# A change to a kernel

A Trainium2 kernel in raw Bass. Each change is traced through the code before it is run; then its result is given, and at the end why.

## The inputs

From the reference program:

~~~python
D_MODEL = 1024
BATCH = 1
SEQ = 256
DEPTH = 2
GRID_W = 64
CTX_LEN = 256
HEAD_DIM = 64
ATT_WIDTH = D_MODEL // 2
ML_WIDTH = D_MODEL // 4
POOL_WIDTH = D_MODEL - ATT_WIDTH - ML_WIDTH
MIX_WIDTH = ATT_WIDTH + ML_WIDTH + POOL_WIDTH
ATT_HEADS = ATT_WIDTH // HEAD_DIM
ATT_KV_HEADS = ATT_HEADS // 4
KV_WIDTH = ATT_KV_HEADS * HEAD_DIM
ML_HEADS = ML_WIDTH // HEAD_DIM
POOL_WINDOWS = (2, 4, 8, 16)
POOL_GROUPS = len(POOL_WINDOWS)
POOL_GROUP_DIM = POOL_WIDTH // POOL_GROUPS
N_GATES = 4 * ML_HEADS
IN_SPLITS = (ATT_WIDTH, KV_WIDTH, KV_WIDTH, ML_WIDTH, ML_WIDTH, ML_WIDTH, ML_WIDTH, N_GATES, POOL_WIDTH)
IN_WIDTH = sum(IN_SPLITS)
IN_OFFSETS = tuple(int(o) for o in np.cumsum(IN_SPLITS)[:-1])
D_FF = -(-8 * D_MODEL // (3 * 256)) * 256
Q_BLOCK = 128
CHUNK = 128
ROPE_THETA = 10000.0
EPS = 1e-6
F32 = jnp.float32
DEPTH_2 = 1
NORM_EPS = 1e-6
D_FF_2 = 2816
ATTN_HEAD_DIM = 64
ATTN_HEADS_PER_GROUP = 4
ATTN_GROUPS = ((128, 1), (512, 4), (2048, 16))
def setup_inputs(seed=0):
    out = dict(first_inputs(seed))
    for name, value in second_inputs(seed + 1).items():
        if name != "x":
            out[name + "_2"] = value
    return out
def setup_inputs(seed=0):
    import zlib
    import numpy as np
    out = dict(_drawn_inputs(seed))
    spreads = {}
    factors = {'q_norm': 8.0,
     'k_norm': 8.0,
     'ml_norm': 7.679,
     'gate_bias_2': 4.885,
     'rwkv_w2_2': 8.0,
     'rwkv_a0_2': 4.299,
     'rwkv_a2_2': 4.651,
     'rwkv_k_k_2': 5.367,
     'rwkv_k_a_2': 3.812,
     'rwkv_ln_w_2': 4.188,
     'rwkv_ln_b_2': 8.0,
     'ffn2_norm_2': 3.095}
    for name, (base, spread) in spreads.items():
        noise = np.random.default_rng([zlib.crc32(name.encode()), seed]).standard_normal(out[name].shape)
        drawn = base * np.exp(spread * noise) if base else spread * noise
        out[name] = jnp.asarray(drawn.astype(out[name].dtype))
    for name, factor in factors.items():
        out[name] = (out[name] * factor).astype(out[name].dtype)
    return out
~~~

## The kernel

This version passes the check below. Parts that the changes do not touch are left out, as marked.

~~~python
from contextlib import ExitStack
import numpy as np
import concourse.bass as bass
from concourse import mybir
F32 = mybir.dt.float32
ALU = mybir.AluOpType
ACT = mybir.ActivationFunctionType
AX = mybir.AxisListType.X
P = 128
D = 1024
KT = D // P
T = 256
TA = 2 * T
# ... lines 14 to 26 left out
AQ, MQ, MO, MK, AK, FM_TILES = 0, 4, 6, 8, 10, 11
MV, MG, AV, PP, TM = 0, 256, 272, 400, 656
RR, RK, RV, RL, R_TILES = 0, 8, 16, 24, 27
def constant_table():
# ... lines 31 to 69 left out
    for qt in range(2):
        nk = (qt + 1) * P
# ... lines 72 to 77 left out
    for g, w in enumerate(POOL_WINDOWS):
        lo, hi = np.maximum(t - w // 2, 0), np.minimum(t + w // 2, T)
# ... lines 80 to 125 left out
PAR_AT, PAR_N = column_map([(f"{n}{l}", k) for l in range(DEPTH) for n, k in PAR1] + PAR2)
# ... lines 127 to 135 left out
for _n, _k, _ in PHASES:
# ... lines 137 to 139 left out
class Chain:
    def __init__(self, eng, sem):
        self.eng, self.sem, self.n, self.reg = eng, sem, 0, None
    def __call__(self, ins):
        ins.then_inc(self.sem, 1)
        self.n += 1
        self.eng.wait_ge(self.sem, self.n if self.reg is None else self.reg + self.n)
# ... lines 147 to 170 left out
def build(nc, dram, out):
    ctx = ExitStack()
    with ctx:
        def sb(name, *shape):
            return ctx.enter_context(nc.sbuf_tensor(name, [P, *shape], F32))
        def sem(name):
            return ctx.enter_context(nc.semaphore(name))
        xT = sb("xT", KT, TA)
        hT = sb("hT", KT, TA)
# ... lines 180 to 187 left out
        ps = ctx.enter_context(nc.psum_tensor("ps", [P, 8, 512], F32))
        def K(name):
            at, n = CONST_AT[name]
            return const[:, at:at + n]
        def C(name, j=0, n=1, rows=slice(0, P)):
            at, _ = PAR_AT[name]
# ... lines 194 to 202 left out
        proj = a(FM_TILES * TA).rearrange("p (m t) -> p m t", t=TA)
        tm = a(4 * TM).rearrange("p (k c) -> p k c", c=TM)
        mixT = a(KT * TA).rearrange("p (m t) -> p m t", t=TA)
# ... lines 206 to 208 left out
        params_in = sem("params_in")
        second_in = sem("second_in")
        loaded = [sem(f"loaded{j}") for j in range(SLOTS)]
        unit_done = sem("unit_done")
        act_out = sem("act_out")
        dve_out = sem("dve_out")
        chains = {e: sem(f"{e}_chain") for e in ("act", "dve", "pool")}
        met = {e: sem(f"{e}_met") for e in ("pe", "act", "dve", "pool")}
        stored = sem("stored")
# ... lines 218 to 240 left out
        def pe_feature_tiles(pe, phase, tiles, rhs, c0, n, kt=KT, per_bank=None, straight=False):
# ... lines 242 to 280 left out
        def act_residual(act, phase, n, gates, tiles):
            def body(j, u, i):
                act.wait_ge(unit_done, u + 1)
                act.wait_ge(dve_out, u - 1)
                for m in range(tiles):
                    for lo, hi, s in gates(i * tiles + m):
                        ins = act.activation(stage_buf[:, j % 2, m * n + lo:m * n + hi],
                                             ps[:, 2 * (j % 2) + (m * n) // 512, (m * n) % 512 + lo:(m * n) % 512 + hi],
                                             ACT.Copy, scale=s)
                ins.then_inc(act_out, 1)
# ... lines 291 to 314 left out
                                  stage_buf[:, j % 2, 0:n], ps[:, 2 * (j % 2) + 1, 0:n], ALU.mult).then_inc(dve_out, 1)
            over_units(dve, f"up{r}", body)
            meet["dve"]()
            dve_residual(dve, f"down{r}", c0, n, 1)
        norm_sq, norm_sum, norm_rt = sem("norm_sq"), sem("norm_sum"), sem("norm_rt")
# ... lines 320 to 344 stand in the diff
        meet, links = {}, {}
        def link(ins):
            links["dve"](ins)
        def alink(ins):
            links["act"](ins)
        def plink(ins):
            links["pool"](ins)
        cond = work[:, 0:KT * 32].rearrange("p (k c) -> p k c", c=32)
        mcol = lambda part, m, s: mod[:, part * KT + m, s:s + 1]
# ... lines 354 to 388 left out
        def evacuate_project(eng, copy, my_out, layer, me):
            def body(j, u, i):
# ... lines 391 to 393 left out
                if tile + 1 < FM_TILES:
                    ins = copy(proj[:, tile + me, c0:c0 + n], ps[:, 2 * (j % 2) + me, 0:n])
                else:
                    if me:
                        eng.wait_ge(act_out, u + 1)
                    ins = copy(proj[:, tile, me * T:(me + 1) * T], ps[:, 2 * (j % 2), me * T:(me + 1) * T])
                ins.then_inc(my_out, 1)
            straight_units(f"fm{layer}", body)
            for phase, cols, at, spare in ((f"tma{layer}", 272, MV, 4), (f"tmb{layer}", 384, AV, 6)):
                def body(j, u, i):
                    eng.wait_ge(unit_done, u + 1)
                    bank = spare if me else 2 * (j % 2)
                    copy(tm[:, 2 * me:2 * me + 2, at:at + cols], ps[:, bank:bank + 2, 0:cols]).then_inc(my_out, 1)
                straight_units(phase, body)
        qk_sq, qk_sum, qk_rt, qk_n, qk_rot, qk_cos, qk_r = (
            sem(f"qk_{x}") for x in ("sq", "sum", "rt", "n", "rot", "cos", "r"))
# ... lines 410 to 424 left out
        def rotate(pe, i, tile):
            m, c0, n, _ = tile
# ... lines 427 to 440 left out
        def root(act, i, n):
# ... lines 442 to 444 left out
            act.activation(qk_buf[3][i % 2][:, 0:n], ps[:, 4 + i % 2, 0:n], ACT.Sqrt, bias=eps_col[:, 0:1]).then_inc(qk_rt, 1)
        def dve_qk(dve, layer):
            def finish(i, tile):
                m, c0, n, _ = tile
# ... lines 449 to 466 left out
        def pool_qk(pool, layer):
            for i, (m, c0, n, _) in enumerate(qk_tiles(layer), 5 * layer):
                pool.wait_ge(qk_n, i + 1)
                if i >= 2:
                    pool.wait_ge(qk_r, i - 1)
                pool.tensor_tensor(qk_buf[2][i % 2][:, 0:n], qk_buf[1][i % 2][:, 0:n], K("cos1")[:, c0:c0 + n], ALU.mult)\
                    .then_inc(qk_cos, 1)
# ... lines 474 to 483 stand in the diff
        AT_BASE = [0, 32, 48]
# ... lines 485 to 559 stand in the diff
        def pool_segments(layer):
            return (0, 1) if layer < DEPTH - 1 else (1,)
        def pe_pool(pe, layer):
            for seg in pool_segments(layer):
                for g in range(4):
                    b = 64 * (g % 2)
                    for s in range(2):
                        mm = pe.matmul(ps[b:b + 64, seg, (g // 2) * T:(g // 2 + 1) * T],
                                       tm[:, 2 * seg + s, PP + 64 * g:PP + 64 * g + 64],
                                       K("band")[:, (s * 4 + g) * T:(s * 4 + g + 1) * T], start=(s == 0), stop=(s == 1),
# ... lines 570 to 578 left out
        def dve_pool(dve, layer):
            dve.wait_ge(pl_mean, layer + 1)
            for seg in pool_segments(layer):
                ins = dve.tensor_copy(pooled[:, :, seg * T:(seg + 1) * T], ps[:, seg, :].rearrange("p (g t) -> p g t", g=2))
            ins.then_inc(pl_in, 1)
# ... lines 584 to 587 left out
        ml_t, ml_abs, ml_ln, ml_rows, ml_cols, ml_d, ml_enm = (
            sem(f"ml_{x}") for x in ("gates_t", "abs", "ln", "rows", "cols", "dcols", "enm"))
        ml_nb, ml_nbs, ml_s, ml_z, ml_e, ml_ez, ml_p, ml_num, ml_h = (
            sem(f"ml_{x}") for x in ("nb", "nb_sb", "s", "z", "e", "masked", "p", "num", "h"))
        ml_sq, ml_hn, ml_hT, ml_one = (sem(f"ml_{x}") for x in ("sq", "hn", "hT", "vones"))
# ... lines 593 to 598 left out
        cols = ma(64).rearrange("p (k d t h) -> p k d t h", k=2, d=2, t=4)
        nb = ma(2 * 2 * TA).rearrange("p (b d t) -> p b d t", b=2, d=2)
        pbuf = ma(8 * TA).rearrange("p (s d t) -> p s d t", s=4, d=2)
        ebuf = ma(4 * TA).rearrange("p (b d t) -> p b d t", b=2, d=2)
# ... lines 603 to 606 left out
        def ml_range(s, d, c0):
            lo, hi = (s * P, TA) if d == 0 else ((0, TA) if s < 2 else (T, T + P) if s == 2 else (T, TA))
            return max(lo, c0), hi
# ... lines 610 to 613 left out
        def ml_tiles(layer):
            return range(0, 4) if layer < DEPTH - 1 else range(2, 4)
        def pe_mlstm(pe, layer):
            c0, _ = unit_tokens(layer, False)
            for ty in range(4):
                for tt in range(4):
                    mm = pe.transpose(ps[0:4, 4 + ty, tt * P:(tt + 1) * P], tm[:, tt, MG + 4 * ty:MG + 4 * ty + 4], K("ident"))
            mm.then_inc(ml_t, 1)
            pe.wait_ge(ml_rows, layer + 1)
            for k, row in enumerate((2, 0)):
                for d in range(2):
                    for tt in range(4):
# ... lines 626 to 646 stand in the diff
                for d in range(2):
                    for tt in ml_tiles(layer):
                        src = list(ml_sources(tt, d))
                        for s in src:
                            mm = pe.matmul(ps[:, (6 if h % 2 else 2) + d, 65 * tt:65 * tt + 65], pbuf[:, s, d, tt * P:(tt + 1) * P],
                                           vones[:, s, h, :], start=(s == src[0]), stop=(s == src[-1]))
                mm.then_inc(ml_num, 1)
            pe.wait_ge(ml_hn, layer + 1)
            for tt in ml_tiles(layer):
                for f in range(2):
                    mm = pe.transpose(ps[:, f, tt * P:(tt + 1) * P],
                                      hsum[:, tt, 2 * f:2 * f + 2, :].rearrange("p h v -> p (h v)"), K("ident"))
            mm.then_inc(ml_hT, 1)
        def act_mlstm(act, layer):
            c0, n = unit_tokens(layer, False)
            act.wait_ge(ml_abs, layer + 1)
            alink(act.activation(ml_e1, ml_e1, ACT.Exp, scale=-1.0))
            act.activation(ml_e1, ml_e1, ACT.Ln, bias=1.0).then_inc(ml_ln, 1)
# ... lines 665 to 684 stand in the diff
            act.activation(hnum[:, 0, t0:4], hsum[:, t0:4], ACT.Square, scale=0.125).then_inc(ml_sq, 1)
            act.activation(proj[:, MO:MO + 2, c0:TA], proj[:, MO:MO + 2, c0:TA], ACT.Sigmoid).then_inc(ml_sig, 1)
            act.wait_ge(ml_ss, layer + 1)
            nn = (4 - t0) * 4
            act.activation(hss[:, 1, 0:nn], hss[:, 0, 0:nn], ACT.Sqrt, bias=eps_col[:, 0:1]).then_inc(ml_rt, 1)
        ml_hsum, ml_sig, ml_ss, ml_rt = sem("ml_hsum"), sem("ml_sig"), sem("ml_ss"), sem("ml_rt")
        def pool_mlstm(pool, layer):
            c0, _ = unit_tokens(layer, False)
            pool.memset(vones[:, :, :, 64:65], 1.0)
            for tt in range(4):
                ins = pool.tensor_copy(vones[:, tt, :, 0:64], tm[:, tt, MV:MV + 256].rearrange("p (h v) -> p h v", h=4))
            ins.then_inc(ml_one, 1)
            for h in range(4):
                for s in range(4):
                    for d in range(2):
                        m = 8 * (4 * layer + h) + 2 * s + d
                        pool.wait_ge(ml_e, m + 1)
                        lo, hi = ml_range(s, d, c0)
                        if lo <= s * P < hi:
                            diag = ebuf[:, s % 2, d, s * P:(s + 1) * P]
                            pool.tensor_tensor(diag, diag, K(f"tri{d}"), ALU.mult).then_inc(ml_ez, 1)
        def dve_mlstm(dve, layer):
            c0, _ = unit_tokens(layer, False)
            dve.memset(zero_row, 0.0)
            dve.wait_ge(ml_t, layer + 1)
            for ty in range(4):
                ins = dve.tensor_scalar(ml_pre[:, ty, :], ps[0:4, 4 + ty, :], C(f"b_gates{layer}", ty, 1, slice(0, 4)), None, ALU.add)
# ... lines 712 to 718 left out
            def scans(dst, a, b, op):
                dve.tensor_tensor_scan(dst[:, 0, :], a[:, 0, :], b[:, 0, :], 0.0, op, op)
                link(dve.tensor_tensor_scan(dst[:, 1, 0:T][:, ::-1], a[:, 1, 0:T][:, ::-1], b[:, 1, 0:T][:, ::-1], 0.0, op, op))
                link(dve.tensor_tensor_scan(dst[:, 1, T:TA][:, ::-1], a[:, 1, T:TA][:, ::-1], b[:, 1, T:TA][:, ::-1],
                                            dst[:, 1, 0:1], op, op))
            scans(B, lf, z.unsqueeze(1).broadcast_to([4, 2, TA]), ALU.add)
            link(dve.tensor_tensor(Dr, li, B, ALU.subtract))
            scans(M, Dr, Dr, ALU.max)
            dve.tensor_scalar(NM, M, -1.0, None, ALU.mult)
# ... lines 728 to 764 stand in the diff
                                              in1=hden[:, 0, :, t0:4], op0=ALU.mult, op1=ALU.max))
                link(dve.tensor_tensor(hden[:, 1, :, t0:4], hden[:, 1, :, t0:4], cols[:, 1, :, t0:4, h], ALU.max))
                link(dve.reciprocal(hden[:, 2, :, t0:4], hden[:, 1, :, t0:4]))
                for d in range(2):
                    ins = dve.tensor_tensor(hnum[:, d, t0:4, h, :], both[:, d, :, 0:64],
# ... lines 770 to 775 stand in the diff
            dve.tensor_reduce(hss[:, 0, 0:nn], hnum[:, 0, t0:4].rearrange("p t h v -> p (t h) v"), AX, ALU.add)\
                .then_inc(ml_ss, 1)
            dve.wait_ge(ml_rt, layer + 1)
            link(dve.reciprocal(hss[:, 1, 0:nn], hss[:, 1, 0:nn]))
            hs = hsum[:, t0:4].rearrange("p t h v -> p (t h) v")
            dve.tensor_tensor(hs, hs, hss[:, 1, 0:nn].unsqueeze(2).broadcast_to([P, nn, 64]), ALU.mult).then_inc(ml_hn, 1)
# ... lines 782 to 789 left out
        ML_EZ = [0, ez_total(0)]
# ... lines 791 to 808 left out
        def copy_out(eng, copy, my_out, phase, pieces):
            def body(j, u, i):
                eng.wait_ge(unit_done, u + 1)
                for o, s in pieces(j, i):
                    ins = copy(o, s)
                ins.then_inc(my_out, 1)
            over_units(eng, phase, body)
        def three_tiles(dst, me):
            def pieces(j, i):
# ... lines 818 to 821 left out
        def value_halves(me):
            def pieces(j, i):
                return [(vtm[:, me, i * 384:(i + 1) * 384], ps[:, 2 * (j % 2) + me, 0:384])]
            return pieces
        def lora_tiles(me):
            def pieces(j, i):
# ... lines 828 to 831 left out
        def bank_each(dst, me, per):
            def pieces(j, i):
# ... lines 834 to 855 left out
        sr_rot, sr_cos, sr_out = (sem(f"sr_{x}") for x in ("rot", "cos", "out"))
# ... lines 857 to 863 left out
        def pool_rope(pool):
            for i in range(6):
                if i >= 2:
                    pool.wait_ge(sr_out, i - 1)
                pool.tensor_tensor(two(s_cos[i % 2]), qkT[:, 2 * i:2 * i + 2, :],
                                   K("cos2").unsqueeze(1).broadcast_to([P, 2, T]), ALU.mult).then_inc(sr_cos, 1)
# ... lines 870 to 877 left out
        S_UNITS = [(qt, hh) for qt in range(2) for hh in range(4)]
        s_max, s_copied = sem("s_max"), sem("s_copied")
# ... lines 880 to 884 left out
        def pe_dilated(pe):
            n = len(S_UNITS)
            for i in range(n + 2):
                if i < n:
                    qt, hh = S_UNITS[i]
                    nk = (qt + 1) * P
# ... lines 891 to 898 left out
                    mm.then_inc(at_s, 1)
                if 1 <= i <= n:
                    qt, hh = S_UNITS[i - 1]
                    blocks = 3 * (qt + 1)
                    pe.wait_ge(at_p, SB + i)
                    if i >= 2:
                        pe.wait_ge(at_pt, SB + i - 1)
# ... lines 906 to 908 left out
                    mm.then_inc(at_t, 1)
                if i >= 2:
                    qt, hh = S_UNITS[i - 2]
                    b = 64 * (hh % 2)
                    pe.wait_ge(at_pt, SB + i - 1)
# ... lines 914 to 919 left out
                    mm.then_inc(at_o, 1)
        def act_dilated(act):
            def turn(i):
                w = 3 * (S_UNITS[i][0] + 1) * P
                act.wait_ge(at_t, SB + i + 1)
                if i >= 2:
                    act.wait_ge(at_o, SB + i - 1)
                act.activation(s_probsT[i % 2][:, 0:w], ps[:, 6:8, :].rearrange("p b n -> p (b n)")[:, 0:w], ACT.Copy)\
                    .then_inc(at_pt, 1)
            for i, (qt, hh) in enumerate(S_UNITS):
                w = 3 * (qt + 1) * P
                act.wait_ge(at_max, SB + i + 1)
                if i >= 2:
                    act.wait_ge(at_t, SB + i - 1)
                act.activation(s_probs[i % 2][:, 0:w], s_masked[i % 2][:, 0:w], ACT.Exp, scale=0.125,
                               bias=s_small[:, 1, i:i + 1], accum_out=s_small[:, 2, i:i + 1]).then_inc(at_exp, 1)
# ... lines 936 to 938 left out
        def dve_dilated(dve):
            n = len(S_UNITS)
            for i in range(n + 1):
                if i < n:
                    qt, hh = S_UNITS[i]
                    w = 3 * (qt + 1) * P
                    dve.wait_ge(at_s, SB + i + 1)
                    if i >= 2:
                        dve.wait_ge(at_exp, SB + i - 1)
                    dve.tensor_tensor(s_masked[i % 2][:, 0:w], s_scores(i, w), K(f"see{qt}"), ALU.add).then_inc(s_max, 1)
                    dve.wait_ge(s_max, i + 1)
                    link(dve.tensor_reduce(s_small[:, 0, i:i + 1], s_masked[i % 2][:, 0:w], AX, ALU.max))
                    dve.tensor_scalar(s_small[:, 1, i:i + 1], s_small[:, 0, i:i + 1], -0.125, None, ALU.mult)\
                        .then_inc(at_max, 1)
                if i >= 1:
                    w = 3 * (S_UNITS[i - 1][0] + 1) * P
                    dve.wait_ge(at_exp, SB + i)
                    link(dve.reciprocal(s_small[:, 3, i - 1:i], s_small[:, 2, i - 1:i]))
                    pr = s_probs[(i - 1) % 2][:, 0:w]
                    dve.tensor_scalar(pr, pr, s_small[:, 3, i - 1:i], None, ALU.mult).then_inc(at_p, 1)
            dve.wait_ge(at_o, SB + n)
# ... lines 960 to 962 left out
        (rw_log, rw_exp, rw_kk, rw_sq, rw_ss, rw_mx, rw_rt, rw_rk, rw_bon, rw_b, rw_lora) = (
            sem(f"rw_{x}") for x in ("log", "exp", "kk", "sq", "ss", "mx", "rt", "rk", "bonus", "b", "lora"))
        (rw_tr, rw_taken, rw_gram, rw_gm, rw_aab, rw_T0, rw_X, rw_P, rw_Pc, rw_U, rw_T, rw_f, rw_fc, rw_z) = (
            sem(f"rw_{x}") for x in ("turned", "taken", "gram", "masked", "aab", "t0", "x", "p", "p_sb", "tp", "t", "f",
# ... lines 967 to 970 left out
        pair = lambda: a(2 * T).rearrange("p (j t) -> p j t", j=2)
# ... lines 972 to 988 left out
        def shift(eng, lk, tile, n, buf, rows=P):
            z, d = rproj[0:rows, tile:tile + n, :], buf[0:rows, 0:n, :]
            eng.tensor_tensor(d[:, :, 1:T], z[:, :, 0:T - 1], z[:, :, 1:T], ALU.subtract)
            lk(eng.tensor_scalar(d[:, :, 0:1], z[:, :, 0:1], -1.0, None, ALU.mult))
            lk(eng.tensor_tensor(d, d, C("mu", tile, n, slice(0, rows)).unsqueeze(2).broadcast_to([rows, n, T]), ALU.mult))
            lk(eng.tensor_tensor(z, z, d, ALU.add))
# ... lines 995 to 1131 left out
        def act_rwkv(act):
# ... lines 1133 to 1137 left out
            for g in range(GROUPS):
# ... lines 1139 to 1145 left out
                act.activation(e_rn, e_kk, ACT.Square).then_inc(rw_sq, 1)
# ... lines 1147 to 1150 left out
                act.activation(e_eWe, e_le, ACT.Exp, scale=-DECAY).then_inc(rw_exp, 1)
# ... lines 1152 to 1157 left out
                act.activation(g_bh, ps[:, 2, :].rearrange("p (q d) -> p q d", d=HD), ACT.Copy).then_inc(rw_taken, 1)
# ... lines 1159 to 1169 left out
                act.activation(g_F, ps[:, 0, :].rearrange("p (q t) -> p q t", q=8), ACT.Copy).then_inc(rw_fc, 1)
# ... lines 1171 to 1175 left out
                act.activation(g_F, g_y, ACT.Square, scale=0.125).then_inc(gn_sq, 1)
                act.wait_ge(gn_ss, g + 1)
                act.activation(g_small[:, 3, :], g_small[:, 2, :], ACT.Sqrt, bias=eps_col[:, 1:2]).then_inc(gn_rt, 1)
# ... lines 1179 to 1197 left out
        def dve_rwkv(dve):
# ... lines 1199 to 1202 left out
            for g in range(GROUPS):
# ... lines 1204 to 1236 left out
                for x in range(4):
                    q0 = 4 * (x % 2) + x // 2
                    ins = dve.tensor_tensor(g_gm[:, q0:q0 + 3:2, :], ps[:, 4 + x, :].rearrange("p (q n) -> p q n", q=2),
                                            K("gram").unsqueeze(1).broadcast_to([P, 2, 256]), ALU.mult)
                ins.then_inc(rw_gm, 1)
# ... lines 1242 to 1246 left out
                for hb in range(2):
                    ins = dve.tensor_tensor(g_T[:, hb::2, 0, :], ps[:, 2 * hb, 0:256].rearrange("p (q t) -> p q t", q=4),
# ... lines 1249 to 1253 left out
                for l in range(LEVELS - 1):
                    for half in range(2):
# ... lines 1256 to 1258 left out
                        dve.tensor_tensor(t, t, ps[:, 6 + half, :], ALU.add).then_inc(rw_T, 1)
# ... lines 1260 to 1262 left out
                for c in range(4):
                    tt, p = c // 2, c % 2
                    rows = slice(64 * p, 64 * p + 64)
                    if c:
                        dve.wait_ge(rs_u, 3 * g + c)
                        for hb in range(2):
                            u = g_Z[rows, 4 * tt + hb:4 * tt + 4:2, :]
                            ins = dve.tensor_tensor(u, u, ps[rows, 3 + 4 * hb, 0:128].rearrange("p (q t) -> p q t", q=2), ALU.add)
                        ins.then_inc(rs_U, 1)
                    if c < 3:
# ... lines 1273 to 1277 left out
                        else:
                            wc = g_eW[:, :, c * CHUNK + CHUNK - 1:c * CHUNK + CHUNK].broadcast_to([P, 2, HD])
                            link(dve.tensor_tensor(g_st2, g_st[:, c % 2], wc, ALU.mult))
                            dve.tensor_tensor(new, g_st2, o, ALU.add).then_inc(rs_st, 1)
# ... lines 1282 to 1284 left out
                for hb in range(2):
                    y = g_y[:, hb::2, :]
                    ins = dve.tensor_tensor(y, y, ps[:, 0 if hb else 6, 0:256].rearrange("p (q t) -> p q t", q=4), ALU.add)
# ... lines 1288 to 1290 left out
                dve.tensor_tensor(g_y, g_y, g_small[:, 1, :].unsqueeze(2).broadcast_to([P, 8, HD]), ALU.add).then_inc(gn_c, 1)
                dve.wait_ge(gn_sq, g + 1)
                dve.wait_ge(gn_c, g + 1)
                dve.tensor_reduce(g_small[:, 2, :], g_F, AX, ALU.add).then_inc(gn_ss, 1)
                dve.wait_ge(gn_rt, g + 1)
                link(dve.reciprocal(g_small[:, 3, :], g_small[:, 3, :]))
                dve.tensor_tensor(g_y, g_y, g_small[:, 3, :].unsqueeze(2).broadcast_to([P, 8, HD]), ALU.mult).then_inc(gn_n, 1)
                dve.wait_ge(gn_t, g + 1)
                for j in range(2):
                    m = 2 * g + j
                    ins = dve.tensor_scalar(yT[:, m, :], ps[:, 6, j * T:(j + 1) * T], C("ln_w", m), C("ln_b", m),
# ... lines 1302 to 1308 left out
        sg_done = sem("sg_done")
        def act_gates(act):
            def body(j, u, i):
                act.wait_ge(unit_done, u + 1)
                act.wait_ge(dve_out, u - 1)
                for x in range(2):
                    ins = act.activation(stage_buf[:, j % 2, x * T:(x + 1) * T], ps[:, 2 * (j % 2) + x, 0:T], ACT.Sigmoid,
                                         bias=C("gate_bias", i + 8 * x))
                ins.then_inc(act_out, 1)
            straight_units("gates", body)
        def dve_gates(dve):
            def body(j, u, i):
# ... lines 1321 to 1324 left out
                dve.tensor_tensor(merged[:, i, :], g[:, 0:T], g[:, T:2 * T], ALU.add).then_inc(dve_out, 1)
            straight_units("gates", body)
        def gate_of(part):
            def gates(m, c0):
                return [(lo, hi, mod[:, bass.ds(m + part * KT, 1), s:s + 1].rearrange("p a b -> p (a b)"))
                        for s in range(2) for lo, hi in [(s * T - c0, s * T - c0 + T)] if lo >= 0]
            return lambda c0: (lambda m: gates(m, c0))
        half = lambda m: [(0, T, 0.5)]
        whole = lambda m: [(0, T, 1.0)]
        def scale_of(i, c0):
            return lambda m: segments(c0, None, lambda s: scl[:, i, m, s:s + 1])
        def shift_of(part, c0):
# ... lines 1337 to 1343 stand in the diff
            meet["pe"] = Meet(pe, "pe")
            pe.wait_ge(params_in, 48)
            for layer in range(DEPTH):
                c0, n = unit_tokens(layer, False)
                meet["pe"]()
                pe_ada(pe, layer, cond)
                meet["pe"]()
                pe_norm(pe, 2 * layer, 0, TA)
# ... lines 1352 to 1402 left out
        def _(act):
# ... lines 1404 to 1462 left out
        def _(dve):
# ... lines 1464 to 1468 left out
            for layer in range(DEPTH):
# ... lines 1470 to 1486 left out
                dve_attention(dve, layer)
                meet["dve"]()
                dve_residual(dve, f"out{layer}", c0, n, 2)
                meet["dve"]()
                dve_norm(dve, 2 * layer + 1, c0, n, hT, scale_of(1, c0), shift_of(3, c0))
# ... lines 1492 to 1504 stand in the diff
            meet["dve"]()
            dve.wait_ge(second_in, 16)
            dve_rope(dve)
            meet["dve"]()
            dve_dilated(dve)
# ... lines 1510 to 1513 left out
            dve_rwkv(dve)
            copy_out(dve, copy, dve_out, "attn_up", bank_each(ya, 1, 2))
            copy_out(dve, copy, dve_out, "rwkv_out", bank_each(yr, 1, 1))
            meet["dve"]()
            dve_gates(dve)
# ... lines 1519 to 1529 stand in the diff
            meet["pool"] = Meet(pool, "pool")
            links["pool"] = Chain(pool, chains["pool"])
            pool.wait_ge(params_in, 48)
            for layer in range(DEPTH):
                for _ in range(4):
                    meet["pool"]()
# ... lines 1536 to 1553 left out
        def _(sp):
            sp.dma_start(par[:, :], dram["par"]).then_inc(params_in, 16)
            sp.dma_start(const[:, 0:COMMON_N + ONE_N], dram["const"]).then_inc(params_in, 16)
            sp.dma_start(xT[:, :, :].rearrange("p k t -> p (k t)"), dram["x"]).then_inc(params_in, 16)
            load_weights(sp)
            sp.wait_ge(met["dve"], meet["dve"].n)
            sp.dma_start(out, hT[:, :, T:TA]).then_inc(stored, 16)
# ... lines 1561 to 1641 left out
~~~

## The check

Each version is built for the chip and then run in the instruction-level simulator with its race detector on. The run must end, and the outputs must be finite and agree with the reference within bounds. A version can fail by a data race, a semaphore race, a deadlock, NaN or inf, wrong values, a read of memory that it has not written, or a refusal by the build. The simulator fills memory that was never written with NaN and refuses most reads of bytes that still belong to an earlier tile.

## Change 1, to the kernel above

~~~diff
--- before.py
+++ after.py
@@ -320,25 +320,33 @@
         square = work[:, WORK - 4096 - 2048 - 512:WORK - 2048 - 512].rearrange("p (m t) -> p m t", t=TA)
         rstd = work[:, WORK - 2048 - 512:WORK - 2048]
         def pe_norm(pe, r, c0, n):
-            pe.wait_ge(norm_sq, r + 1)
             for k in range(KT):
+                if k % 2 == 0:
+                    pe.wait_ge(norm_sq, 4 * r + k // 2 + 1)
                 mm = pe.matmul(ps[:, 5, 0:n], K("ones"), square[:, k, 0:n], start=(k == 0), stop=(k == KT - 1))
             mm.then_inc(norm_sum, 1)
         def act_norm(act, r, c0, n):
-            act.activation(square[:, :, 0:n], xT[:, :, c0:c0 + n], ACT.Square, scale=1.0 / 32).then_inc(norm_sq, 1)
+            for k in range(0, KT, 2):
+                act.activation(square[:, k:k + 2, 0:n], xT[:, k:k + 2, c0:c0 + n], ACT.Square, scale=1.0 / 32)\
+                    .then_inc(norm_sq, 1)
             act.wait_ge(norm_sum, r + 1)
             act.activation(rstd[:, 0:n], ps[:, 5, 0:n], ACT.Sqrt, bias=eps_col[:, 0:1]).then_inc(norm_rt, 1)
         def dve_norm(dve, r, c0, n, dst, scale, shift):
             dve.wait_ge(norm_rt, r + 1)
             link(dve.reciprocal(rstd[:, 0:n], rstd[:, 0:n]))
-            link(dve.tensor_tensor(square[:, :, 0:n], xT[:, :, c0:c0 + n],
-                                   rstd[:, 0:n].unsqueeze(1).broadcast_to([P, KT, n]), ALU.mult))
             for m in range(KT):
-                for (lo, hi, s), (_, _, b) in zip(scale(m), shift(m)):
-                    if b is None:
-                        dve.tensor_scalar(dst[:, m, c0 + lo:c0 + hi], square[:, m, lo:hi], s, None, ALU.mult)
-                    else:
-                        dve.tensor_scalar(dst[:, m, c0 + lo:c0 + hi], square[:, m, lo:hi], s, b, ALU.mult, ALU.add)
+                for lo, hi, s in scale(m):
+                    dve.scalar_tensor_tensor(out=dst[:, m, c0 + lo:c0 + hi], in0=xT[:, m, c0 + lo:c0 + hi], scalar=s,
+                                             in1=rstd[:, lo:hi], op0=ALU.mult, op1=ALU.mult).then_inc(norm_x, 1)
+            if shift is not None:
+                pieces = [(m, piece) for m in range(KT) for piece in shift(m)]
+                for i, (m, (lo, hi, b)) in enumerate(pieces):
+                    dve.wait_ge(norm_x, norm_done[0] + i + 1)
+                    dst_m = dst[:, m, c0 + lo:c0 + hi]
+                    dve.tensor_scalar(dst_m, dst_m, b, None, ALU.add)
+            norm_done[0] += sum(len(scale(m)) for m in range(KT))
+        norm_x = sem("norm_x")
+        norm_done = [0]
         def segments(c0, n, col):
             return [(s * T - c0, s * T - c0 + T, col(s)) for s in range(2) if c0 <= s * T]
         from_blocks = {"pe": [], "act": [], "dve": [], "pool": []}
@@ -474,10 +482,9 @@
         at_s, at_max, at_exp, at_p, at_t, at_pt, at_o, at_out = (
             sem(f"at_{x}") for x in ("scores", "max", "exp", "probs", "turned", "probsT", "o", "out"))
         aa = Area(mixer_free)
-        probs = [aa(768) for _ in range(2)]
-        probsT = [aa(768) for _ in range(2)]
+        probs = [aa(TA) for _ in range(3)]
+        probsT = [aa(TA) for _ in range(2)]
         at_small = aa(4 * 64).rearrange("p (k n) -> p k n", k=4)
-        at_masked = [aa(768) for _ in range(2)]
         def attention_units(layer):
             tiles = range(4) if layer < DEPTH - 1 else range(2, 4)
             return [(qt, h // 2, h % 2, (2 if qt < 2 else 4) * P) for qt in tiles for h in range(8)]
@@ -485,75 +492,73 @@
         def pe_attention(pe, layer):
             units, base = attention_units(layer), AT_BASE[layer]
             n = len(units)
-            for i in range(n + 2):
+            for i in range(n + 3):
                 if i < n:
                     qt, j, b, nk = units[i]
-                    g = base + i
-                    if i >= 2:
-                        pe.wait_ge(at_exp, g - 1)
-                    pe.matmul(ps[:, 4 + g % 2, 0:nk], proj[64 * b:64 * b + 64, AQ + j, qt * P:(qt + 1) * P],
+                    if i >= 3:
+                        pe.wait_ge(at_exp, base + i - 2)
+                    pe.matmul(ps[:, 3 + i % 3, 0:nk], proj[64 * b:64 * b + 64, AQ + j, qt * P:(qt + 1) * P],
                               proj[64 * b:64 * b + 64, AK, 0:nk], start=True, stop=True).then_inc(at_s, 1)
-                if 1 <= i <= n:
-                    qt, j, b, nk = units[i - 1]
-                    g = base + i - 1
-                    pe.wait_ge(at_p, g + 1)
-                    if i >= 3:
-                        pe.wait_ge(at_pt, g - 1)
+                if 2 <= i < n + 2:
+                    x = i - 2
+                    nk = units[x][3]
+                    pe.wait_ge(at_p, base + x + 1)
+                    if x >= 2:
+                        pe.wait_ge(at_pt, base + x - 1)
                     for s in range(nk // P):
-                        mm = pe.transpose(ps[:, 6 + g % 2, s * P:(s + 1) * P], probs[g % 2][:, s * P:(s + 1) * P], K("ident"))
+                        mm = pe.transpose(ps[:, 6 + x % 2, s * P:(s + 1) * P], probs[x % 3][:, s * P:(s + 1) * P], K("ident"))
                     mm.then_inc(at_t, 1)
-                if i >= 2:
-                    qt, j, b, nk = units[i - 2]
-                    g = base + i - 2
-                    pe.wait_ge(at_pt, g + 1)
-                    if i - 2 >= 8 and b == 0:
-                        pe.wait_ge(at_out, g // 2 - 3)
+                if i >= 3:
+                    x = i - 3
+                    qt, j, b, nk = units[x]
+                    pe.wait_ge(at_pt, base + x + 1)
+                    if x >= 6 and b == 0:
+                        pe.wait_ge(at_out, (base + x) // 2 - 2)
                     for s in range(nk // P):
-                        mm = pe.matmul(ps[64 * b:64 * b + 64, (g // 2) % 4, 0:P], tm[:, s, AV + 64 * b:AV + 64 * b + 64],
-                                       probsT[g % 2][:, s * P:(s + 1) * P], start=(s == 0), stop=(s == nk // P - 1),
+                        mm = pe.matmul(ps[64 * b:64 * b + 64, (x // 2) % 3, 0:P], tm[:, s, AV + 64 * b:AV + 64 * b + 64],
+                                       probsT[x % 2][:, s * P:(s + 1) * P], start=(s == 0), stop=(s == nk // P - 1),
                                        skip_group_check=True)
                     mm.then_inc(at_o, 1)
         def act_attention(act, layer):
             units, base = attention_units(layer), AT_BASE[layer]
-            for i, (qt, j, b, nk) in enumerate(units):
-                g = base + i
-                act.wait_ge(at_max, g + 1)
+            n = len(units)
+            for i in range(n + 2):
+                if i < n:
+                    nk = units[i][3]
+                    act.wait_ge(at_max, base + i + 1)
+                    if i >= 3:
+                        act.wait_ge(at_t, base + i - 2)
+                    act.activation(probs[i % 3][:, 0:nk], ps[:, 3 + i % 3, 0:nk], ACT.Exp, scale=0.125,
+                                   bias=at_small[:, 1, i:i + 1], accum_out=at_small[:, 2, i:i + 1]).then_inc(at_exp, 1)
                 if i >= 2:
-                    act.wait_ge(at_t, g - 1)
-                act.activation(probs[g % 2][:, 0:nk], ps[:, 4 + g % 2, 0:nk], ACT.Exp, scale=0.125,
-                               bias=at_small[:, 1, i:i + 1], accum_out=at_small[:, 2, i:i + 1]).then_inc(at_exp, 1)
-                if i >= 1:
-                    turned(act, g - 1, units[i - 1][3], i - 1)
-            turned(act, base + len(units) - 1, units[-1][3], len(units) - 1)
-        def turned(act, g, nk, i):
-            act.wait_ge(at_t, g + 1)
-            if i >= 2:
-                act.wait_ge(at_o, g - 1)
-            act.activation(probsT[g % 2][:, 0:nk], ps[:, 6 + g % 2, 0:nk], ACT.Copy).then_inc(at_pt, 1)
+                    x = i - 2
+                    nk = units[x][3]
+                    act.wait_ge(at_t, base + x + 1)
+                    if x >= 2:
+                        act.wait_ge(at_o, base + x - 1)
+                    act.activation(probsT[x % 2][:, 0:nk], ps[:, 6 + x % 2, 0:nk], ACT.Copy).then_inc(at_pt, 1)
         def dve_attention(dve, layer):
             units, base = attention_units(layer), AT_BASE[layer]
             n = len(units)
-            for i in range(n + 3):
+            for i in range(n + 4):
                 if i < n:
-                    qt, j, b, nk = units[i]
-                    g = base + i
-                    dve.wait_ge(at_s, g + 1)
-                    link(dve.tensor_reduce(at_small[:, 0, i:i + 1], ps[:, 4 + g % 2, 0:nk], AX, ALU.max))
+                    nk = units[i][3]
+                    dve.wait_ge(at_s, base + i + 1)
+                    link(dve.tensor_reduce(at_small[:, 0, i:i + 1], ps[:, 3 + i % 3, 0:nk], AX, ALU.max))
                     dve.tensor_scalar(at_small[:, 1, i:i + 1], at_small[:, 0, i:i + 1], -0.125, None, ALU.mult)\
                         .then_inc(at_max, 1)
                 if 1 <= i <= n:
-                    normalise(dve, base + i - 1, i - 1, units[i - 1][3])
-                if i >= 3:
-                    qt, j, b, nk = units[i - 3]
+                    x = i - 1
+                    dve.wait_ge(at_exp, base + x + 1)
+                    link(dve.reciprocal(at_small[:, 3, x:x + 1], at_small[:, 2, x:x + 1]))
+                    pr = probs[x % 3][:, 0:units[x][3]]
+                    dve.tensor_scalar(pr, pr, at_small[:, 3, x:x + 1], None, ALU.mult).then_inc(at_p, 1)
+                if i >= 4:
+                    x = i - 4
+                    qt, j, b, nk = units[x]
                     if b == 1:
-                        pair = (base + i - 3) // 2
-                        dve.wait_ge(at_o, base + i - 2)
-                        dve.tensor_copy(mixT[:, j, qt * P:(qt + 1) * P], ps[:, pair % 4, 0:P]).then_inc(at_out, 1)
-        def normalise(dve, g, i, nk):
-            dve.wait_ge(at_exp, g + 1)
-            link(dve.reciprocal(at_small[:, 3, i:i + 1], at_small[:, 2, i:i + 1]))
-            dve.tensor_scalar(probs[g % 2][:, 0:nk], probs[g % 2][:, 0:nk], at_small[:, 3, i:i + 1], None, ALU.mult)\
-                .then_inc(at_p, 1)
+                        dve.wait_ge(at_o, base + x + 1)
+                        dve.tensor_copy(mixT[:, j, qt * P:(qt + 1) * P], ps[:, (x // 2) % 3, 0:P]).then_inc(at_out, 1)
         pl_mean, pl_in, pl_y, pl_out = (sem(f"pl_{x}") for x in ("mean", "in", "y", "out"))
         pa = Area(mixer_free)
         pooled = pa(2 * TA).rearrange("p (g t) -> p g t", t=TA)
@@ -626,21 +631,25 @@
                         mm = pe.transpose(ps[:, 4, 4 * ((k * 2 + d) * 4 + tt):4 * ((k * 2 + d) * 4 + tt) + 4],
                                           ml_row[:, row + d, tt * P:(tt + 1) * P], K("ident")[0:4, 0:4])
             mm.then_inc(ml_cols, 1)
-            for h in range(4):
-                hh = 4 * layer + h
-                b = 64 * (h % 2)
+            def running_max(h):
                 for d in range(2):
-                    n = 2 * hh + d
+                    n = 2 * (4 * layer + h) + d
                     if n > 8 * layer:
                         pe.wait_ge(ml_nbs, n)
                     pe.matmul(ps[:, 5, 0:TA], K("sel")[0:4, h * P:(h + 1) * P], ml_row[:, 6 + d, :], start=True, stop=True)\
                         .then_inc(ml_nb, 1)
+            running_max(0)
+            for h in range(4):
+                hh = 4 * layer + h
+                b = 64 * (h % 2)
                 for s in range(4):
                     n = 4 * hh + s
                     if n >= 2 + 16 * layer:
                         pe.wait_ge(ml_p, n - 1)
                     pe.matmul(ps[:, n % 2, c0:TA], proj[b:b + 64, MK + h // 2, s * P:(s + 1) * P],
                               proj[b:b + 64, MQ + h // 2, c0:TA], start=True, stop=True).then_inc(ml_s, 1)
+                if h < 3:
+                    running_max(h + 1)
                 pe.wait_ge(ml_p, 4 * hh + 4)
                 if h >= 2:
                     pe.wait_ge(ml_h, hh - 1)
@@ -665,20 +674,23 @@
             act.wait_ge(ml_cols, layer + 1)
             act.activation(cols[:, 1].rearrange("p d t h -> p (d t h)"), ps[:, 4, 32:64], ACT.Exp, scale=-1.0)\
                 .then_inc(ml_enm, 1)
-            k = 16 * layer * 2
-            for h in range(4):
+            def take_running_max(h):
                 hh = 4 * layer + h
                 for d in range(2):
                     act.wait_ge(ml_nb, 2 * hh + d + 1)
                     if h >= 2:
                         act.wait_ge(ml_z, 8 * (hh - 1))
                     act.activation(nb[:, h % 2, d, :], ps[:, 5, 0:TA], ACT.Copy).then_inc(ml_nbs, 1)
+            take_running_max(0)
+            for h in range(4):
                 for s in range(4):
                     for d in range(2):
                         lo, hi = ml_range(s, d, c0)
-                        m = 8 * hh + 2 * s + d
+                        m = 8 * (4 * layer + h) + 2 * s + d
                         act.wait_ge(ml_z, m + 1)
                         act.activation(ebuf[:, s % 2, d, lo:hi], ebuf[:, s % 2, d, lo:hi], ACT.Exp).then_inc(ml_e, 1)
+                    if s == 2 and h < 3:
+                        take_running_max(h + 1)
             act.wait_ge(ml_h, 4 * layer + 4)
             act.wait_ge(ml_hsum, layer + 1)
             t0 = ml_tiles(layer)[0]
@@ -728,37 +740,18 @@
             dve.tensor_tensor(B, B, M, ALU.add).then_inc(ml_rows, 1)
             dve.wait_ge(ml_enm, layer + 1)
             link(dve.tensor_copy(cols[:, 0].rearrange("p d t h -> p (d t h)"), ps[:, 4, 0:32]))
-            ez = 0
-            for h in range(4):
+            t0 = ml_tiles(layer)[0]
+            def log_weights(n):
+                h, s = n // 4, n % 4
+                for d in range(2):
+                    lo, hi = ml_range(s, d, c0)
+                    dve.wait_ge(ml_nbs, 2 * (4 * layer + h) + d + 1)
+                    dve.tensor_scalar(ebuf[:, s % 2, d, lo:hi], nb[:, h % 2, d, lo:hi], cols[:, 0, d, s, h:h + 1], 0.0,
+                                      ALU.add, ALU.min).then_inc(ml_z, 1)
+            def outputs(h):
                 hh = 4 * layer + h
-                for s in range(4):
-                    n = 4 * hh + s
-                    for d in range(2):
-                        lo, hi = ml_range(s, d, c0)
-                        m = 8 * hh + 2 * s + d
-                        dve.wait_ge(ml_nbs, 2 * hh + d + 1)
-                        dve.tensor_scalar(ebuf[:, s % 2, d, lo:hi], nb[:, h % 2, d, lo:hi], cols[:, 0, d, s, h:h + 1], 0.0,
-                                          ALU.add, ALU.min).then_inc(ml_z, 1)
-                    dve.wait_ge(ml_s, n + 1)
-                    if s == 0 and h >= 1:
-                        dve.wait_ge(ml_num, hh)
-                    for d in range(2):
-                        lo, hi = ml_range(s, d, c0)
-                        m = 8 * hh + 2 * s + d
-                        dve.wait_ge(ml_e, m + 1)
-                        if lo <= s * P < hi:
-                            ez += 1
-                            dve.wait_ge(ml_ez, ML_EZ[layer] + ez)
-                        ins = dve.scalar_tensor_tensor(out=pbuf[:, s, d, lo:hi], in0=ps[:, n % 2, lo:hi], scalar=0.125,
-                                                       in1=ebuf[:, s % 2, d, lo:hi], op0=ALU.mult, op1=ALU.mult)
-                        if d == 0:
-                            link(ins)
-                    ins.then_inc(ml_p, 1)
-                    dve.wait_ge(ml_p, n + 1)
                 dve.wait_ge(ml_num, hh + 1)
-                dve.wait_ge(ml_enm, layer + 1)
                 bank = 6 if h % 2 else 2
-                t0 = ml_tiles(layer)[0]
                 both = ps[:, bank:bank + 2, 0:260].rearrange("p d (t c) -> p d t c", c=65)[:, :, t0:4]
                 link(dve.tensor_copy(hden[:, 0, :, t0:4], both[:, :, :, 64]))
                 link(dve.scalar_tensor_tensor(out=hden[:, 1, :, t0:4], in0=hden[:, 0, :, t0:4], scalar=-1.0,
@@ -770,6 +763,29 @@
                                             hden[:, 2, d, t0:4].unsqueeze(2).broadcast_to([P, 4 - t0, 64]), ALU.mult)
                 ins.then_inc(ml_h, 1)
                 dve.wait_ge(ml_h, hh + 1)
+            ez = ML_EZ[layer]
+            log_weights(0)
+            for n in range(16):
+                h, s = n // 4, n % 4
+                hh, m = 4 * layer + h, 16 * layer + n
+                if n + 1 < 16:
+                    log_weights(n + 1)
+                dve.wait_ge(ml_s, m + 1)
+                if s == 0 and h >= 1:
+                    dve.wait_ge(ml_num, hh)
+                for d in range(2):
+                    lo, hi = ml_range(s, d, c0)
+                    dve.wait_ge(ml_e, 2 * m + d + 1)
+                    if lo <= s * P < hi:
+                        ez += 1
+                        dve.wait_ge(ml_ez, ez)
+                    ins = dve.scalar_tensor_tensor(out=pbuf[:, s, d, lo:hi], in0=ps[:, m % 2, lo:hi], scalar=0.125,
+                                                   in1=ebuf[:, s % 2, d, lo:hi], op0=ALU.mult, op1=ALU.mult)
+                ins.then_inc(ml_p, 1)
+                dve.wait_ge(ml_p, m + 1)
+                if s == 1 and h >= 1:
+                    outputs(h - 1)
+            outputs(3)
             dve.tensor_tensor(hsum[:, t0:4], hnum[:, 0, t0:4], hnum[:, 1, t0:4], ALU.add).then_inc(ml_hsum, 1)
             dve.wait_ge(ml_sq, layer + 1)
             nn = (4 - t0) * 4
@@ -1337,7 +1353,6 @@
             return lambda m: segments(c0, None, lambda s: mod[:, part * KT + m, s:s + 1])
         def plain(name):
             return lambda m: [(0, T, C(name, m))]
-        none = lambda m: [(0, T, None)]
         block = ctx.enter_context(nc.Block())
         @block.tensor
         def _(pe):
@@ -1492,13 +1507,13 @@
                 meet["dve"]()
                 dve_ffn(dve, layer, c0, n)
                 meet["dve"]()
-            dve_norm(dve, 4, T, T, xT, plain("final_norm"), none)
+            dve_norm(dve, 4, T, T, xT, plain("final_norm"), None)
             meet["dve"]()
-            dve_norm(dve, 5, T, T, hT, plain("ffn1_norm"), none)
+            dve_norm(dve, 5, T, T, hT, plain("ffn1_norm"), None)
             meet["dve"]()
             dve_ffn(dve, 2, T, T)
             meet["dve"]()
-            dve_norm(dve, 6, T, T, hT, plain("mix_norm"), none)
+            dve_norm(dve, 6, T, T, hT, plain("mix_norm"), None)
             meet["dve"]()
             copy_out(dve, copy, dve_out, "qk", three_tiles(qkT, 1))
             copy_out(dve, copy, dve_out, "v", value_halves(1))
@@ -1519,11 +1534,11 @@
             meet["dve"]()
             dve_residual(dve, "w_o", T, T, 2)
             meet["dve"]()
-            dve_norm(dve, 7, T, T, hT, plain("ffn2_norm"), none)
+            dve_norm(dve, 7, T, T, hT, plain("ffn2_norm"), None)
             meet["dve"]()
             dve_ffn(dve, 3, T, T)
             meet["dve"]()
-            dve_norm(dve, 8, T, T, hT, plain("final_norm_2"), none)
+            dve_norm(dve, 8, T, T, hT, plain("final_norm_2"), None)
             meet["dve"]()
         @block.gpsimd
         def _(pool):
~~~

### Trace

**Step 1. Hunks in order.**
- Norm: `act_norm` makes four Squares of two tiles, each incrementing `norm_sq`. `pe_norm` waits per pair. `dve_norm` drops the product in `square`, uses `scalar_tensor_tensor` with `xT` and `rstd`, then adds shifts in place, ordered by the new `norm_x`.
- Attention: `probs` becomes 3×512, `probsT` 2×512, and `at_masked` goes. Scores are in banks 3-5, transposes in 6-7, outputs in 0-2. The loops have n+3 (PE), n+2 (ACT) and n+4 (DVE) trips.
- mLSTM PE: `running_max(h+1)` (bank 5) moves ahead of the numerators of h.
- mLSTM ACT: `take_running_max(h+1)` is placed after s == 2.
- mLSTM DVE: `log_weights(n+1)` runs one ahead, `outputs(h-1)` moves to s == 1 of h, and a `link` on d == 0 is removed.
- `none` is replaced by `None` in five calls.

**Step 2. Norm, PE and ACT.** The wait is `4 * r + k // 2 + 1`. For r=0, k=0,2,4,6 it waits 1,2,3,4. For r=8 it waits 33..36. ACT adds 4 per norm, and the calls run r = 0..8, so after r=7 the count is 32. The Square of pair 1 writes tiles 2-3 while PE reads tiles 0-1, so the bytes are disjoint. ACT writes `rstd` only after `norm_sum`. ACT's Sqrt reads bank 5 after the last matmul, whose increment rides on k=7; matmuls complete in program order.

**Step 3. Norm, DVE.** Is `rstd` ready for its same-engine reader? The reciprocal is wrapped in `link`, which waits for completion. Ranges: for c0=0, `segments` gives (0,256) and (256,512); the destination and `xT` use c0+lo and `rstd` uses lo. For c0=T only s=1 qualifies, giving lo=0, hi=256. Both match. The arithmetic is (x·s)·rstd, then + b, the same up to rounding. Both tensor inputs start at partition 0 in SBUF, as does the pointer scalar.

The shift pass reads what the first pass wrote. With n=TA there are 16 pieces, in the same (m, piece) order as the increments, and piece i waits `norm_done[0] + i + 1`. Next call: `norm_done` is 16 and the waits are 17..32. With `None` the count still advances by 8, as do the increments. Only DVE increments `norm_x`. Norm 4 has dst = `xT`: each instruction reads and writes the same elements, and ACT's Squares of `xT` precede `norm_rt`. The name `norm_x` is bound before any block calls the function.

**Step 4. Attention slots.** Score bank 3+i%3: unit 3 reuses bank 3 and waits `at_exp >= base+1`, the exp of unit 0, which itself followed `at_max`, so DVE's reading is over too. Middle, i=16: waits base+14, unit 13, and 13%3 = 16%3 = 1.

`probs[i % 3]`: ACT at i=3 waits `at_t >= base+1`; the transpose of unit 0 came after DVE's scaling (`at_p`). Bank 6+x%2: x=2 waits `at_pt` base+1. `probsT[x % 2]`: x=2 waits `at_o` base+1. Output bank (x//2)%3: x=6 is pair 3, bank 0, and waits `(base+6)//2 - 2` = base/2+1, so pair 0 is copied. For base=32 that is 17, and layer 0 left 16. The largest nk is 512, which fits a 512-wide buffer and a bank. Unit parity: h runs 0..7 inside qt, so b = x%2 and the b == 0 guard catches every new pair.

**Step 5. Attention progress.** PE trip i: S(i) needs E(i-3); T(i-2) needs P(i-2) and the copy of i-4; O(i-3) needs the copy of i-3 and, from x=6 on at b == 0, the `at_out` of the pair three before. ACT trip i: E(i) needs max(i) and T(i-3), the copy of i-2 needs T(i-2) and O(i-4). DVE trip i: max(i) needs S(i), P(i-1) needs E(i-1), and the output of i-4 needs O(i-4). Could PE stall at O(i-3)? Its copy is in ACT trip i-1, behind E(i-1), which needs S(i-1) and T(i-4), both earlier on PE. No cycle appears. Tails for n=32: PE T(31) at i=33 < 34, O(31) at i=34, ACT's copy of 31 at i=33, DVE's output 31 at i=35. All are within the ranges.

**Step 6. Attention memory.** The new area is 3·512+2·512+256 words, smaller than before. Bank 3 now holds scores from the first trip. What stands between it and the previous phase's bank 3 is in lines 1470-1486 and their PE counterpart, which are left out. Whether a left-out line names `at_masked` cannot be read either; the dilated code shown uses `s_masked` and `s_probs`.

**Step 7. mLSTM, running max.** For h=1, d=0: n=2 and PE waits `ml_nbs >= 2`, so head 0's copies have left bank 5. For d=1 it waits 3. Layer 1, h=0: n=8 has no wait, n=9 waits 9. ACT writes `nb[:, h % 2]` for h=2 while head 1 is current: it waits `ml_z >= 8*(hh-1)` = 8 in layer 0, which is all of head 0. Right slot, right count.

Can the early position lock up? DVE at n=3 calls `log_weights(4)`, needing `nbs` 3 and 4. ACT gives them after the exps of n=2, which need `log_weights(2)` from trip n=1. PE's bank 5 matmul follows score 3, needing `ml_p` 2, the product of n=1. Both are before trip 3, so it proceeds.

**Step 8. `ebuf` and `pbuf`.** Does `log_weights(n+1)` overwrite a live slot? Slot (n+1)%2 was last used by n-1; the DVE product read it and `dve.wait_ge(ml_p, m + 1)` closed that trip. That product had waited for ACT (`ml_e`) and, on the diagonal, Pool (`ml_ez`). With n=15 no further call is made. The exp wait is `ml_e >= 2*m+d+1`; m=16 in layer 1 gives 33, after 32 in layer 0. `ez` starts at `ML_EZ[layer]` and counts the same diagonal cases.

The removed link: d=0 and d=1 write different `pbuf` planes and read different `ebuf` planes, so neither feeds the other. VectorE's queue is strict FIFO by the Trainium skill's PSUM page, and the increment sits on the later instruction; the DRAIN described on its VectorE page makes each start after its predecessor unless overlapped. The printed scans and copies carry the increment on the last of a run in the same way. `pbuf` reuse at s == 0 waits `ml_num >= hh`.

**Step 9. Delayed outputs.** `outputs(0)` runs at n=5 and waits `ml_num` 1; PE issues that before head 1's scores, after `ml_p` 4. Num(2) reuses banks 2-3 and waits `ml_h >= hh-1` = 1, which `outputs(0)` gives at n=5. Num(3) waits 2, given at n=9. `outputs(2)` comes at n=13 and `outputs(3)` last, before `hsum`. While `outputs(1)` reads banks 6-7, PE may write 2-3 or 0-1: disjoint. The dropped `ml_enm` wait is covered by the one before `log_weights(0)`. `hden` is reused only after `dve.wait_ge(ml_h, hh + 1)`.

**Step 10. Weighing.** No printed line shows a lost order, a short count or a wrong index. The riskiest new access is `log_weights(n+1)` into the `ebuf` slot of n-1, closed by `dve.wait_ge(ml_p, m + 1)`. Remaining doubt lies in bank 3's first use after the unseen phase boundary, and in the removed link. A pass is expected.

Verdict before the run: it passes the check (chance of passing: 84 in 100).

### Result

The version passed the check.

## Why change 1 passed

A near version deadlocked:

~~~text
DeadlockException: Deadlock detected!
simulate(): machine quiescent with 64 timeline(s) still parked — deadlock:
  core 0 I-10758: parked on SemWait { wait: SyncWait { sync_type: semaphore, id: 150, ant_name: Some("ml_e"), wait_mode: sem_ge_imm, wait_value: Some(9), wait_reg: None }, receive_overhead_ns: 35 }
  core 0 I-12008: parked on SemWait { wait: SyncWait { sync_type: semaphore, id: 106, ant_name: Some("unit_done"), wait_mode: sem_ge_reg, wait_value: None, wait_reg: Some("SP_tmp_11284") }, receive_overhead_ns: 0 }
[cut]
~~~

From that version to this one (the hunks that bear on the fault; 5 others are left out):

~~~diff
--- before.py
+++ after.py
@@ -624,13 +632,15 @@
                                           ml_row[:, row + d, tt * P:(tt + 1) * P], K("ident")[0:4, 0:4])
             mm.then_inc(ml_cols, 1)
-            for h in range(4):
-                hh = 4 * layer + h
-                b = 64 * (h % 2)
+            def running_max(h):
                 for d in range(2):
-                    n = 2 * hh + d
+                    n = 2 * (4 * layer + h) + d
                     if n > 8 * layer:
                         pe.wait_ge(ml_nbs, n)
                     pe.matmul(ps[:, 5, 0:TA], K("sel")[0:4, h * P:(h + 1) * P], ml_row[:, 6 + d, :], start=True, stop=True)\
                         .then_inc(ml_nb, 1)
+            running_max(0)
+            for h in range(4):
+                hh = 4 * layer + h
+                b = 64 * (h % 2)
                 for s in range(4):
                     n = 4 * hh + s
@@ -639,4 +649,6 @@
                     pe.matmul(ps[:, n % 2, c0:TA], proj[b:b + 64, MK + h // 2, s * P:(s + 1) * P],
                               proj[b:b + 64, MQ + h // 2, c0:TA], start=True, stop=True).then_inc(ml_s, 1)
+                if h < 3:
+                    running_max(h + 1)
                 pe.wait_ge(ml_p, 4 * hh + 4)
                 if h >= 2:
@@ -663,6 +675,5 @@
             act.activation(cols[:, 1].rearrange("p d t h -> p (d t h)"), ps[:, 4, 32:64], ACT.Exp, scale=-1.0)\
                 .then_inc(ml_enm, 1)
-            k = 16 * layer * 2
-            for h in range(4):
+            def take_running_max(h):
                 hh = 4 * layer + h
                 for d in range(2):
@@ -671,10 +682,14 @@
                         act.wait_ge(ml_z, 8 * (hh - 1))
                     act.activation(nb[:, h % 2, d, :], ps[:, 5, 0:TA], ACT.Copy).then_inc(ml_nbs, 1)
+            take_running_max(0)
+            for h in range(4):
                 for s in range(4):
                     for d in range(2):
                         lo, hi = ml_range(s, d, c0)
-                        m = 8 * hh + 2 * s + d
+                        m = 8 * (4 * layer + h) + 2 * s + d
                         act.wait_ge(ml_z, m + 1)
                         act.activation(ebuf[:, s % 2, d, lo:hi], ebuf[:, s % 2, d, lo:hi], ACT.Exp).then_inc(ml_e, 1)
+                    if s == 2 and h < 3:
+                        take_running_max(h + 1)
             act.wait_ge(ml_h, 4 * layer + 4)
             act.wait_ge(ml_hsum, layer + 1)
~~~

The tightest place is the head boundary. At n=3 `log_weights(n + 1)` calls `log_weights(4)`, which waits `ml_nbs` 3 and 4, head 1's running max, before the product that raises `ml_p` to 4. So those copies must not depend on `ml_p` 4. They do not: `running_max(h + 1)` stands before `pe.wait_ge(ml_p, 4 * hh + 4)`. It follows score 3, which needs only `ml_p` 2, and ACT copies after the s=2 exps, whose inputs come from trip n=1.

In the near version PE formed head 1's running max at the start of the next head, behind `ml_p` 4. PE then waits for DVE's product n=3, DVE for `ml_nbs` 3, and ACT for `ml_nb` 3 from PE. The message names one wait on `ml_e` at 9. Head 0 gives exactly 8 exps, so this is the first one of head 1; likely it is Pool's `pool.wait_ge(ml_e, m + 1)` at m=8. The waits of the cycle itself are not in the printed part of the message. The rule comes from the code: a wait moved earlier on one engine needs its producer ahead of every wait on what that engine does later. The PE move alone appears to break the cycle (not run), since ACT could also copy after head 0's last exp.

On a chip. No chip run of this version is shown, and a pass in the simulator leaves that open.

The trace in hindsight. The forecast was right. Step 7 decided it: it asked whether "the early position" locks up and traced `ml_nbs` 3 and 4 back to `ml_p` 2, though it did not name the wait on `ml_p` 4 that the old position stood behind. Step 9 is false where it says "PE may write 2-3 or 0-1": `outputs(1)` runs after `ml_p` 10, while the numerators of head 2 need 12, so PE can write banks 0-1 and, through `running_max(3)`, bank 5. The banks stay disjoint from 6-7. Step 6 rested on left-out lines; the pass settles its `at_masked` doubt, and its bank 3 doubt for the simulator only. Likewise for the removed `link` in step 8.

To carry over. When one engine's loop is made to run a step ahead, trace the first step across an outer-loop boundary and check that its input is issued before any wait on the work the engine now does after that step.
